# A change to a kernel

A Trainium2 kernel in Tile. Each change is traced through the code before it is run; then its result is given, and at the end why.

## The inputs

From the reference program:

~~~python
D_MODEL = 1024
BATCH = 1
SEQ = 2048
DEPTH = 1
MIX_WIDTH = D_MODEL
HEAD_DIM = 64
RWKV_WIDTH = MIX_WIDTH // 2
ATTN_WIDTH = MIX_WIDTH - RWKV_WIDTH
RWKV_HEADS = RWKV_WIDTH // HEAD_DIM
ATTN_HEADS = ATTN_WIDTH // HEAD_DIM
DECAY_LORA = 64
AAA_LORA = 64
GATE_LORA = 128
DILATED_PAIRS = ((128, 1), (512, 4), (2048, 16))
ATTN_BLOCK = 128
D_FF = -(-8 * D_MODEL // (3 * 256)) * 256
NORM_EPS = 1e-6
GN_EPS = 64e-5
RWKV_SHIFT_COLS = 3 * RWKV_WIDTH + DECAY_LORA + AAA_LORA + GATE_LORA
IN_COLS = RWKV_SHIFT_COLS + 3 * ATTN_WIDTH
kernel_name = 'hybrid_rwkv7_dilated_attn'
_first_inputs = setup_inputs
_narrow_inputs = setup_inputs
~~~

The reference program's inputs, by name, type and shape:

~~~text
x: float32 [1, 2048, 1024]
mix_norm_g: float32 [1, 1024]
w_in: float32 [1, 1024, 3328]
mu_shift: float32 [1, 1792]
decay_w0: float32 [1, 512]
decay_w2: float32 [1, 64, 512]
iclr_a0: float32 [1, 512]
iclr_a2: float32 [1, 64, 512]
gate_g2: float32 [1, 128, 512]
k_k: float32 [1, 512]
k_a: float32 [1, 512]
r_k: float32 [1, 8, 64]
ln_x_w: float32 [1, 512]
ln_x_b: float32 [1, 512]
attn_out_g: float32 [1, 512]
w_out: float32 [1, 1024, 1024]
ffn_norm_g: float32 [1, 1024]
w_gate: float32 [1, 1024, 2816]
w_up: float32 [1, 1024, 2816]
w_down: float32 [1, 2816, 1024]
final_norm_g: float32 [1024]
~~~

## The kernel

This version passes the check below. Parts that the changes do not touch are left out, as marked.

~~~python
import math
from contextlib import ExitStack
import concourse.bass as bass
import concourse.tile as tile
from concourse import mybir
from concourse.masks import make_identity
from concourse._compat import with_exitstack
F32 = mybir.dt.float32
F32R = mybir.dt.float32r
BF16 = mybir.dt.bfloat16
AF = mybir.ActivationFunctionType
ALU = mybir.AluOpType
AX = mybir.AxisListType
PSUM = bass.MemoryType.PSUM
DRAM = bass.MemoryType.DRAM
P = 128
S = 2048
D = 1024
KT = D // P
W = 512
HEADS = 8
HD = 64
TB = 512
NB = S // TB
CH = 64
NCH = TB // CH
NT = TB // P
NPAIR = W // P
D_FF = 2816
FT = D_FF // P
EPS = 1e-6
GN_EPS = 64e-5
LOGC = -0.5 * math.exp(-0.5)
SHIFT_TILES = 14
BR = ((128, 1), (512, 4), (2048, 16))
NEG = -1.0e30
def f32(ap):
    return ap.bitcast(F32)
# ... lines 39 to 66 left out
):
# ... lines 68 to 71 left out
    out2 = out[0]
    w_in2 = w_in[0]
    def dump(name, ap, idx=None):
        if name in dbg:
            dst = dbg[name] if idx is None else dbg[name][idx]
            nc.sync.dma_start(out=dst, in_=ap)
    dram = ctx.enter_context(tc.tile_pool(name="dram", bufs=1, space=DRAM))
    qT = dram.tile([W, S], F32, name="qT")
    kT = dram.tile([W, S], F32, name="kT")
    vN = dram.tile([S, HEADS, HD + 1], F32, name="vN")
    yA = dram.tile([S, W], F32, name="yA")
    cst = ctx.enter_context(tc.tile_pool(name="cst", bufs=1))
    ident = cst.tile([P, P], F32, name="ident")
    make_identity(nc, ident)
    neg_half = cst.tile([P, 16], F32, name="neg_half")
    nc.gpsimd.memset(neg_half, -0.5)
    amask = cst.tile([P, 2 * P], BF16, name="amask")
    mask4 = cst.tile([P, P // 4, 4], BF16, name="mask4")
    def build_masks():
        res = cst.tile([P, 4], F32, name="res")
        nc.vector.tensor_reduce(out=res, in_=ident.rearrange("p (a c) -> p c a", c=4), axis=AX.X, op=ALU.max)
        nc.vector.tensor_scalar(out=res, in0=res, scalar1=-1.0, scalar2=-NEG, op0=ALU.add, op1=ALU.mult)
        nc.vector.tensor_copy(out=mask4, in_=res.unsqueeze(1).to_broadcast([P, P // 4, 4]))
        nc.gpsimd.memset(amask, 0.0)
        m4 = mask4.rearrange("p a c -> p (a c)")
        for m, sign in ((amask[:, 0:P], 1), (amask[:, P:], -1), (m4, -1)):
            nc.gpsimd.affine_select(
                out=m, in_=m, pattern=[[sign, P]], base=0, channel_multiplier=-sign,
                compare_op=ALU.is_ge, fill=NEG,
            )
# ... lines 102 to 112 left out
    vec = cst.tile([P, nrow], F32, name="vec")
    col = {}
    at_ = 0
    for name, _, n in rows:
# ... lines 117 to 119 left out
    def rms_inv(pool, ss, scale, eps, who):
        n = ss.shape[-1]
        t = pool.tile([P, n], F32, name=f"{who}_t", bufs=2)
        nc.vector.tensor_scalar(out=t, in0=ss, scalar1=scale, scalar2=eps, op0=ALU.mult, op1=ALU.add)
        r = pool.tile([P, n], F32, name=f"{who}_r", bufs=2)
        nc.gpsimd.tensor_tensor(out=r, in0=t, in1=neg_half[:, :n], op=ALU.pow)
        return r
    def drive(dense, messy, done=(), hand_over=False, rest=True):
        debt, wait = 0.0, None
        for req in messy:
            if wait in done:
                wait = None
            if isinstance(req, tuple):
                while req not in done:
                    next(dense)
                debt = 0.0
                continue
            debt += req
            while debt > 0:
                cost = next(dense, None) if wait is None else 0.0
                if cost is None and hand_over:
                    return
                if isinstance(cost, tuple):
                    if cost not in done:
                        wait = cost
                    continue
                if wait or cost is None:
                    debt = 0.0
                    break
                debt -= cost
        if rest:
            for _ in dense:
                pass
    class Weights:
        def __init__(self, pool, srcs, raw_bufs, bufs):
            self.pool, self.srcs, self.raw_bufs, self.bufs = pool, srcs, raw_bufs, bufs
            self.raw, self.ready, self.loaded, self.split = [], [], 0, 0
        def load(self):
            if self.loaded < len(self.srcs):
                src = self.srcs[self.loaded]
                raw = self.pool.tile([P] + list(src.shape[1:]), F32, name="wraw", tag="wraw", bufs=self.raw_bufs)
                nc.sync.dma_start(out=raw, in_=src)
                self.raw.append(raw)
                self.loaded += 1
        def halve(self):
            if self.split < len(self.srcs):
# ... lines 166 to 168 left out
                hi = self.pool.tile(list(raw.shape), F32R, name="whi", tag="whi", bufs=self.bufs)
                nc.scalar.copy(out=hi, in_=raw)
                lo = self.pool.tile(list(raw.shape), F32R, name="wlo", tag="wlo", bufs=self.bufs)
# ... lines 172 to 174 left out
                while self.loaded < self.split + self.raw_bufs - 1 and self.loaded < len(self.srcs):
                    self.load()
        def take(self):
            while len(self.ready) < self.bufs - 1 and self.split < len(self.srcs):
                self.halve()
            return self.ready.pop(0)
    def three(ps, lhs, rhs, first, last):
        nc.tensor.matmul(ps, lhsT=lhs[0], rhs=rhs[0], start=first, stop=False)
        nc.tensor.matmul(ps, lhsT=lhs[0], rhs=rhs[1], start=False, stop=False)
        nc.tensor.matmul(ps, lhsT=lhs[1], rhs=rhs[0], start=False, stop=last)
    STEP = 0.65
    X_LEAD = 5
    EARLY = 60
    Y_LAT0 = 5.0
    Y_LAT = 8.0
    F_COST = 3.0, 1.0, 1.0, 0.0, 0.0
    A_TAIL, A_START, A_FIRST, A_REST, HOLD = 0.5, 0.6, 1.14, 2.0, 1.6
    rwkv_ctx, proj_ctx = ExitStack(), ExitStack()
    chp = rwkv_ctx.enter_context(tc.tile_pool(name="chp", bufs=1, side="right"))
    ps_c = rwkv_ctx.enter_context(tc.tile_pool(name="ps_c", bufs=2, space=PSUM, side="right"))
    ps_y = rwkv_ctx.enter_context(tc.tile_pool(name="ps_y", bufs=1, space=PSUM, side="right"))
    sp = proj_ctx.enter_context(tc.tile_pool(name="sp", bufs=1))
    ps_d = proj_ctx.enter_context(tc.tile_pool(name="ps_d", bufs=2, space=PSUM))
    ps_t = proj_ctx.enter_context(tc.tile_pool(name="ps_t", bufs=2, space=PSUM))
    mgb = sp.tile([P, D], F32, name="mgb")
    nc.scalar.dma_start(out=mgb, in_=mix_norm_g[0:1].to_broadcast([P, D]))
    ones64 = chp.tile([P, CH], F32, name="ones64")
    maskS = chp.tile([P, CH], F32, name="maskS")
    maskI = chp.tile([P, CH], F32, name="maskI")
    headsel = sp.tile([P, 2], F32, name="headsel")
    reset = sp.tile([P, TB], BF16, name="reset")
    g2 = chp.tile([P, W], F32, name="g2")
    wa2 = sp.tile([P, W], F32, name="wa2")
    lnw = chp.tile([P, W], F32, name="lnw")
    lnb = chp.tile([P, W], F32, name="lnb")
    omu = sp.tile([P, SHIFT_TILES], F32, name="omu")
    w0h = sp.tile([P, NPAIR], F32, name="w0h")
    a0h = sp.tile([P, NPAIR], F32, name="a0h")
    kkh_c = sp.tile([P, NPAIR], F32, name="kkh_c")
    kah = sp.tile([P, NPAIR], F32, name="kah")
    kam = sp.tile([P, NPAIR], F32, name="kam")
    carry = sp.tile([P, SHIFT_TILES], F32, name="carry")
    def constants():
        vrow = chp.tile([nrow, P], F32, name="vrow", tag="xs", bufs=1)
        at = 0
        for _, src, n in rows:
# ... lines 221 to 241 left out
        vps = ps_t.tile([P, 512], F32, name="vps", tag="t")
        nc.tensor.transpose(vps[:, :nrow], vrow, ident[:nrow, :nrow])
        nc.vector.tensor_copy(out=vec, in_=vps[:, :nrow])
        for o, src, mul, add in (
            (omu, "mu", -1.0, 1.0), (w0h, "w0", 0.5, 0.0), (a0h, "a0", 0.5, 0.0), (kkh_c, "kk", 0.5, 0.0),
            (kah, "ka", 0.5, 0.0), (kam, "ka", -0.5, 1.0),
        ):
            nc.vector.tensor_scalar(out=o, in0=col[src], scalar1=mul, scalar2=add, op0=ALU.mult, op1=ALU.add)
    def new_suv():
        return chp.tile([P, NPAIR, 2, HD], F32, name="suv", bufs=4)
    ORDER = [12, 0, 4, 1, 5, 2, 6, 3, 7, 8, 9, 10, 11, 13, 22, 23, 24, 25] + list(range(14, 22))
# ... lines 253 to 260 left out
    got, done = {}, set()
    def load_x(b, i):
        rows_ = slice(b * TB + i * P, b * TB + (i + 1) * P)
        if i < 2:
            xt = sp.tile([P, 2, W], F32, name="xt", bufs=2)
            nc.sync.dma_start(out=xt, in_=x2[rows_, :].rearrange("p (h c) -> p h c", h=2))
            return [xt[:, 0], xt[:, 1]]
        halves = []
        for h, tag in enumerate((("L", "tmp"), ("Pi", "ta"))[i - 2]):
            xt = sp.tile([P, W], F32, name=f"xt_{tag}", tag=tag)
            nc.sync.dma_start(out=xt, in_=x2[rows_, h * W : (h + 1) * W])
            halves.append(xt)
        return halves
    def norm_in(halves):
        junk = sp.tile([P, 2, W], BF16, name="junk", tag="rse")
        ss = sp.tile([P, 2], F32, name="ss", bufs=2)
# ... lines 277 to 279 left out
        inv = rms_inv(sp, ss[:, 0:1], 1.0 / D, EPS, "mn")
        def scale():
            for h in range(2):
                pin(nc.vector.scalar_tensor_tensor(
                    out=halves[h], in0=halves[h], scalar=inv, in1=mgb[:, h * W : (h + 1) * W],
                    op0=ALU.mult, op1=ALU.mult,
                ))
        return scale
    def dense_in():
# ... lines 289 to 293 left out
        h_hi = sp.tile([P, KT, TB], F32R, name="h_hi")
        h_lo = sp.tile([P, KT, TB], F32R, name="h_lo")
        def turn_x(i, kq):
            pt = ps_t.tile([P, 4, P], F32, name="pt", tag="t")
            for k in range(4):
                nc.tensor.transpose(pt[:, k, :], xts[i][kq][:, k * P : (k + 1) * P], ident)
            sl = (slice(None), slice(kq * 4, kq * 4 + 4), slice(i * P, (i + 1) * P))
            nc.scalar.copy(out=h_hi[sl], in_=pt)
            nc.vector.tensor_tensor(out=h_lo[sl], in0=pt, in1=f32(h_hi[sl]), op=ALU.subtract)
# ... lines 303 to 307 left out
        for b in range(nblocks):
            t0 = b * TB
            for at, ct in enumerate(ORDER):
# ... lines 311 to 315 left out
                pd = ps_d.tile([P, TB], F32, name="pd", tag="d")
# ... lines 317 to 332 left out
                if ct < SHIFT_TILES:
# ... lines 334 to 337 left out
                    m = sp.tile([P, TB + 1], F32, name="mshift", bufs=1)
                    nc.vector.tensor_copy(out=m[:, 0:1], in_=carry[:, ct : ct + 1])
                    nc.scalar.activation(out=m[:, 1:], in_=pd, func=AF.Copy, scale=col["mu"][:, ct : ct + 1])
                    o = pool.tile([P, TB], F32, name=name, bufs=bufs)
                    nc.vector.scalar_tensor_tensor(
# ... lines 343 to 345 left out
                    if ct == 12:
                        nc.scalar.activation(out=o[0:HD, :], in_=o[0:HD, :], func=AF.Tanh)
                    elif ct == 13:
                        nc.scalar.activation(out=o, in_=o, func=AF.Tanh, scale=0.5)
                        nc.vector.tensor_scalar(out=o, in0=o, scalar1=0.5, scalar2=0.5, op0=ALU.mult, op1=ALU.add)
                    got[b, ct] = o
                else:
                    o = sp.tile([P, TB], F32, name="qkv", bufs=1)
# ... lines 354 to 358 left out
                    else:
                        def turn_v(o=o, ct=ct, t0=t0):
                            pt = ps_t.tile([P, NT, P], F32, name="pv", tag="t")
                            for i in range(NT):
                                nc.tensor.transpose(pt[:, i, :], o[:, i * P : (i + 1) * P], ident)
                            o2 = sp.tile([P, NT, 2, HD + 1], F32, name="vn", bufs=1)
                            nc.gpsimd.memset(o2[:, :, :, HD : HD + 1], 1.0)
                            nc.scalar.copy(out=o2[:, :, :, 0:HD], in_=pt.rearrange("p i (h d) -> p i h d", d=HD))
                            h0 = (ct - 22) * 2
                            nc.scalar.dma_start(
                                out=vN[t0 : t0 + TB, h0 : h0 + 2, :].rearrange("(i p) h d -> p i (h d)", p=P),
                                in_=o2.rearrange("p i h d -> p i (h d)"),
                            )
                        later.append(turn_v)
                done.add((b, ct))
    def rwkv():
        suv_next = new_suv()
        nc.gpsimd.memset(suv_next[0:HD, :, 0, :], 0.0)
        nc.gpsimd.memset(suv_next[HD:P, :, 1, :], 0.0)
        for b in range(nblocks):
# ... lines 379 to 381 left out
            bon = chp.tile([P, NT, HEADS], F32, name="bon", bufs=1)
            pc = chp.tile([P, NCH, NPAIR], F32, name="pc", bufs=2)
            Wt, BKT, front = [], [], {}
            TAB = chp.tile([P, NPAIR * NCH, CH], F32, name="TAB")
            def start_pair(j):
                js = slice(j * P, (j + 1) * P)
                r, kx = got[b, j], got[b, 4 + j]
                zp = ps_t.tile([P, TB], F32, name="zp", tag="t")
                nc.tensor.matmul(zp, lhsT=wa2[0:HD, js], rhs=xwa[0:HD, :], start=True, stop=True)
                L = sp.tile([P, TB], F32, name="L")
                nc.scalar.activation(out=L, in_=zp, func=AF.Tanh, scale=0.5, bias=w0h[:, j : j + 1])
                ap_ = ps_t.tile([P, TB], F32, name="ap_", tag="t")
                nc.tensor.matmul(ap_, lhsT=wa2[HD:P, js], rhs=xwa[HD:P, :], start=True, stop=True)
                odd = j % 2
                ta = (chp if odd else sp).tile(
                    [P, TB], F32, name="ta", tag="bv" if odd else "ta", bufs=2 if odd else 1
                )
                nc.scalar.activation(out=ta, in_=ap_, func=AF.Tanh, scale=0.5, bias=a0h[:, j : j + 1])
                ksq = chp.tile([P, TB], F32, name="ksq", tag="sq")
                nc.scalar.activation(out=ksq, in_=kx, func=AF.Square, scale=col["kk"][:, j : j + 1])
                nc.vector.tensor_scalar(out=L, in0=L, scalar1=1.0, scalar2=None, op0=ALU.add)
                nc.vector.tensor_tensor_scan(out=L, data0=reset, data1=L, initial=0.0, op0=ALU.mult, op1=ALU.add)
                yield Y_SQ
                npz = ps_t.tile([P, NT, 2], F32, name="npz", tag="t")
# ... lines 406 to 409 left out
                n2 = sp.tile([P, NT, 2], F32, name="n2")
                nc.vector.tensor_scalar(out=n2, in0=npz, scalar1=1e-24, scalar2=None, op0=ALU.max)
                rs = sp.tile([P, NT, 2], F32, name="rs")
                nc.gpsimd.tensor_tensor(
                    out=rs.rearrange("p a b -> p (a b)"), in0=n2.rearrange("p a b -> p (a b)"),
                    in1=neg_half[:, : NT * 2], op=ALU.pow,
                )
                Pd = sp.tile([P, NCH, CH + 1], F32, name="Pd")
                nc.gpsimd.memset(Pd[:, :, 0:1], 1.0)
                nc.scalar.activation(
                    out=Pd[:, :, 1:], in_=L.rearrange("p (c t) -> p c t", t=CH), func=AF.Exp, scale=LOGC
                )
                Pi = (chp if odd else sp).tile([P, TB], F32, name="Pi", tag="y" if odd else "Pi", bufs=1)
                nc.scalar.activation(out=Pi, in_=L, func=AF.Exp, scale=-LOGC)
                nc.gpsimd.tensor_scalar(
                    out=pc[:, :, j : j + 1], in0=Pd[:, :, CH : CH + 1], scalar1=1.0, scalar2=None, op0=ALU.mult
                )
                yield Y_F
                rse = sp.tile([P, NT * 2, HD], F32, name="rse", tag="rse")
# ... lines 429 to 431 left out
                Wj = chp.tile([P, NCH, 5, CH], F32, name=f"W{j}")
                BK = chp.tile([P, NCH, 2, CH], F32, name="BK", tag="big4", bufs=2)
                tmp = sp.tile([P, TB], F32, name="tmp")
# ... lines 435 to 455 left out
            for j in range(NPAIR):
                rse, Pd, Pi, ta, Wj, BK, tmp = front.pop(j)
                kx = got[b, 4 + j]
                Wt.append(Wj)
                rsb = ps_t.tile([P, TB], F32, name="rsb", tag="t")
                for i in range(NT):
# ... lines 462 to 464 left out
                kkh = sp.tile([P, TB], F32, name="kkh")
# ... lines 466 to 488 left out
                bp = ps_t.tile([P, NT, 2], F32, name="bp", tag="t")
# ... lines 490 to 495 left out
                for e in range(2):
                    es = slice(e * HD, (e + 1) * HD)
                    ks = slice((1 - e) * HD, (2 - e) * HD)
                    for c0 in range(0, NCH, 4):
                        tp = ps_t.tile([P, 4, 2, CH], F32, name="tp", tag="t")
# ... lines 501 to 519 left out
                BTj = chp.tile([P, NCH, P], F32, name=f"BKT{j}")
                BKT.append(BTj)
                for c0 in range(0, NCH, 4):
                    tp = ps_t.tile([P, 4, P], F32, name="tp2", tag="t")
# ... lines 524 to 530 left out
            UT = chp.tile([P, 32, 32], F32, name="UT", tag="big4", bufs=2)
            NU = NPAIR * NCH
            nc.vector.transpose(out=UT.rearrange("p s t -> p t s"), in_=TAB[:, :, 0:32].rearrange("p u t -> p t u"))
            yield UT_WAIT
            M = chp.tile([P, 32, 32], F32, name="M", tag="big4", bufs=2)
            nc.gpsimd.memset(M, 0.0)
            nc.gpsimd.memset(M.rearrange("p a b -> p (a b)")[:, 0 : 1024 : 33], 1.0)
            for s in range(31):
                n, w = 31 - s, s + 1
                up = chp.tile([P, 256], F32, name="up", tag="xs", bufs=1)
# ... lines 541 to 549 left out
            M1 = chp.tile([P, NU, 32], F32, name="M1")
# ... lines 551 to 558 left out
            for g in range(0, NU, U2):
                qp = ps_c.tile([P, U2, 32], F32, name="qp", tag="c")
# ... lines 561 to 571 left out
            for g in range(0, NU, U2):
                mp = ps_c.tile([P, U2, 32], F32, name="mp", tag="c")
# ... lines 574 to 586 left out
            V = [got[b, 8 + j] for j in range(NPAIR)]
            suv, bvs, side = {}, {}, []
            def take_v(i):
                vp_ = ps_c.tile([P, NPAIR, 2, HD], F32, name="vp_", tag="c")
# ... lines 591 to 598 left out
                def bonus():
                    bv = chp.tile([P, HEADS, HD], F32, name="bv", bufs=2)
                    pin(nc.vector.tensor_tensor(
                        out=bv, in0=vp_.rearrange("p j e d -> p (j e) d"),
                        in1=bon[:, i, :].unsqueeze(2).to_broadcast([P, HEADS, HD]), op=ALU.mult,
                    ))
                    bvf = bv.rearrange("p h d -> p (h d)")
                    nc.gpsimd.tensor_tensor(out=bvf, in0=bvf, in1=lnb, op=ALU.add)
                    bvs[i] = bv
                return bonus
            def norm_out(i, ye, bv):
                y = chp.tile([P, HEADS, HD], F32, name="y", bufs=1)
                for e in range(2):
                    nc.scalar.copy(out=y[:, e : HEADS : 2, :], in_=ye[e])
                mean = chp.tile([P, HEADS], F32, name="mean")
# ... lines 614 to 619 left out
                sq = chp.tile([P, HEADS, HD], F32, name="sq")
                nc.scalar.activation(out=sq, in_=y, func=AF.Square)
                yield
                var = chp.tile([P, HEADS], F32, name="var")
# ... lines 624 to 634 left out
                gp = ps_c.tile([P, W], F32, name="gp", tag="c")
# ... lines 636 to 639 left out
            def aside():
                if side and next(side[0], "end") == "end":
                    side.pop(0)
            take_v(0)()
            yield CH_V
            for c in range(NCH):
# ... lines 646 to 648 left out
                if q == 0:
                    ye = [ps_y.tile([P, NPAIR, HD], F32, name=f"y{e}") for e in range(2)]
                xp = ps_c.tile([P, NPAIR, HD], F32, name="xp", tag="c")
# ... lines 652 to 657 left out
                xs = chp.tile([P, NPAIR, HD], F32, name="xs", tag="xs", bufs=1)
                with tc.high_priority(EARLY):
                    nc.scalar.copy(out=xs, in_=xp)
                s0p = chp.tile([P, NPAIR, HD], F32, name="s0p")
                for e in range(2):
# ... lines 663 to 667 left out
                    for j in range(NPAIR):
                        nc.tensor.matmul(
                            ye[e][qs, j, :], lhsT=Wt[j][es, c, 4, :], rhs=now[es, j, e, :],
                            start=(j == 0), stop=False, skip_group_check=True,
                        )
                aside()
                yield CH_X
                up_ = ps_c.tile([P, NPAIR, HD], F32, name="up_", tag="c")
# ... lines 676 to 687 left out
                s_ps = ps_c.tile([P, NPAIR, HD], F32, name="s_ps", tag="c")
# ... lines 689 to 694 left out
                st = chp.tile([P, NPAIR, HD], F32, name="st")
# ... lines 696 to 708 left out
                for e in range(2):
                    for j in range(NPAIR):
                        nc.tensor.matmul(
                            ye[e][qs, j, :], lhsT=Wt[j][:, c, 2 * e + 1, :], rhs=now[:, j, e, :],
                            start=False, stop=True, skip_group_check=True,
                        )
                if bonus:
                    bonus()
                if q == 1:
                    side.append(norm_out(i, ye, bvs.pop(i)))
                aside()
                yield CH_S
# ... lines 721 to 723 left out
    UT_WAIT, INV_STEP, MERGE_WAIT, CH_STEP = 2.0, 0.9, 2.0, 1.3
    CH_V, CH_X, CH_U, CH_S, MERGE_STEP = 3.0, 1.3, 1.6, 1.3, 1.3
    Y_XWA, Y_KX, Y_SQ, Y_F, Y_G, Y_A, Y_C, Y_L, Y_T = 1.5, 2.0, 1.9, 3.0, 2.4, 1.5, 2.2, 6.0, 0.8
    heads_a = rwkv()
    drive(dense_in(), heads_a, done, hand_over=True)
    proj_ctx.close()
    OW = HD + 2
    OA = HD + 1
    R3 = BR[2][1]
    yB = dram.tile([S, W], F32, name="yB")
    x1p = dram.tile([S, D], F32, name="x1p")
    o2D = dram.tile([S, HEADS, OW], F32, name="o2D")
    o3A = dram.tile([TB, HEADS, OW], F32, name="o3A")
    o3B = dram.tile([S - TB, HEADS, OW], F32, name="o3B")
    ap = ctx.enter_context(tc.tile_pool(name="ap", bufs=1, reuse_waits="tile"))
    ps_s = ctx.enter_context(tc.tile_pool(name="ps_s", bufs=2, space=PSUM, reuse_waits="tile"))
    ps_p = ctx.enter_context(tc.tile_pool(name="ps_p", bufs=1, space=PSUM, reuse_waits="tile"))
    ps_o = ctx.enter_context(tc.tile_pool(name="ps_o", bufs=1, space=PSUM, reuse_waits="tile"))
    aog = ap.tile([P, W], F32, name="aog")
    nc.scalar.dma_start(out=aog, in_=attn_out_g[0:1].to_broadcast([P, W]))
    def split_q(hi, raw):
        nc.scalar.copy(out=hi, in_=raw)
        nc.vector.tensor_tensor(out=hi[HD:P], in0=raw[HD:P], in1=f32(hi[HD:P]), op=ALU.subtract)
    def split_k(hi, lo, raw):
        nc.scalar.copy(out=hi, in_=raw)
        nc.vector.tensor_tensor(out=lo, in0=raw, in1=f32(hi), op=ALU.subtract)
    def load_dup(dst, src):
        nc.sync.dma_start(out=dst[0:HD], in_=src)
        nc.sync.dma_start(out=dst[HD:P], in_=src)
    def chain_(*gens):
        for g in gens:
            yield from g
    class Unit:
        def __init__(self, group, nk, jobs, after=None):
            self.group, self.nk, self.jobs, self.after = group, nk, jobs, after
            self.n = len(group)
        def scores(self):
            n, nk = self.n, self.nk
            self.mxs = [ap.tile([P, n, 1], F32, name=f"mx{n}", tag="mxs", bufs=8) for _ in self.jobs]
            self.prs = [ap.tile([P, n, nk], F32, name=f"pr{nk}", tag="pr", bufs=5) for _ in self.jobs]
            ps = ps_s.tile([P, n, nk], F32, name="s_att", tag="s")
            for g, (q, kh, kl) in enumerate(self.group):
                nc.tensor.matmul(ps[:, g, :], lhsT=q, rhs=kh, start=True, stop=False)
                nc.tensor.matmul(ps[:, g, :], lhsT=q, rhs=kl, start=False, stop=True)
            for (mask, _, _), pr, mx in zip(self.jobs, self.prs, self.mxs):
                for g in range(n):
                    nc.vector.tensor_tensor_reduce(
                        out=pr[:, g, :], in0=ps[:, g, :], in1=mask, scale=-0.125, scalar=-NEG,
                        op0=ALU.add, op1=ALU.min, accum_out=mx[:, g],
                    )
                for g in range(n):
                    nc.scalar.activation(out=pr[:, g, :], in_=pr[:, g, :], func=AF.Exp, scale=-1.0, bias=mx[:, g])
        def turned(self, j):
            n, kbs, pr = self.n, self.nk // P, self.prs[j]
            pt = ps_p.tile([P, n, kbs, P], F32, name="pt_att", tag="p")
            for g in range(n):
                for kb in range(kbs):
                    nc.tensor.transpose(pt[:, g, kb, :], pr[:, g, kb * P : (kb + 1) * P], ident)
            pts = ap.tile([P, n, kbs, P], F32, name="pts", tag="pts", bufs=2)
            cp = (nc.scalar.copy, nc.vector.tensor_copy)[turns[0] % 2]
            turns[0] += 1
            cp(out=pts, in_=pt)
            return self, j, pts
        def values(self, j, pts):
            n, kbs = self.n, self.nk // P
            _, vb, o = self.jobs[j]
            po = ps_o.tile([P, n, OA], F32, name="po", tag="o")
# ... lines 791 to 798 left out
            nc.gpsimd.tensor_copy(out=o[:, :, OA:OW], in_=self.mxs[j])
            if self.after and j == len(self.jobs) - 1:
                self.after()
            yield ATT
    turns = [0]
    def flow(units, ahead=2):
        waiting, ready = [], []
        def last():
            v = ready.pop(0)
            yield from v[0].values(*v[1:])
        def one():
            u = waiting.pop(0)
            if isinstance(u, tuple):
                if ready:
                    yield from last()
                done.add(u)
                return
            for j in range(len(u.jobs)):
                now = u.turned(j)
                yield ATT
                if ready:
                    yield from last()
                ready.append(now)
        for u in units:
            if callable(u):
                for step in u():
                    if waiting and step is not False:
                        yield from one()
                continue
# ... lines 828 to 830 left out
            if not isinstance(u, tuple):
                u.scores()
                yield ATT
            waiting.append(u)
            if len(waiting) > ahead:
                yield from one()
            for g in list(sides):
                cost = next(g, None)
                if cost is None:
                    sides.remove(g)
                elif cost:
                    yield cost
        while waiting:
            yield from one()
        while ready:
            yield from last()
        for g in sides:
            yield from g
    oo1s = {}
    oo2 = ap.tile([P, NT, HEADS, OW], F32, name="oo2")
    NK = R3 * P
    q_all = ap.tile([P, NK], F32R, name="q_all")
    k_all = ap.tile([P, 2, NK], F32R, name="k_all")
    rk_all = ap.tile([P, 2 * TB], F32, name="rk_all")
    sides, spare = [], []
    def heads_of(head, prep, second, after):
        for h in range(HEADS):
            nxt = None
            if h + 1 < HEADS:
                second[h + 1] = h % 2 == 0 and bool(spare)
                nxt = prep(h + 1)
            elif after:
                nxt = after()
                next(nxt)
# ... lines 865 to 868 left out
            if nxt and beside:
                if nxt in sides:
                    sides.remove(nxt)
                for _ in nxt:
                    pass
            elif nxt:
                yield lambda nxt=nxt: nxt
    def attention(b):
# ... lines 877 to 879 left out
        nb = 2 if b else 1
        n1, n2 = TB + lead, TB + back
        vs, raws, cur, second = {}, {}, {}, {0: False}
        def out1():
            if b > 1:
                return oo1s[1]
            if b not in oo1s:
                oo1s[b] = ap.tile([P, NT, HEADS, OW], F32, name="oo1", tag="oo1", bufs=1)
            return oo1s[b]
        def load_v(hp):
            h2 = slice(hp * 2, hp * 2 + 2)
            vv = ap.tile([P, 13, 2, OA], F32, name="vv", tag="v", bufs=2)
            v1 = vv[:, 0 : NT + 1]
            nc.sync.dma_start(
                out=v1[:, 1 - lead // P :], in_=vN[t0 - lead : t0 + TB, h2, :].rearrange("(n i) h d -> i n h d", i=P)
            )
            v2 = vv[:, NT + 1 :].rearrange("p (n r) h d -> p n r h d", n=2)
            for nn in range(1 - back // TB, 2):
                r0 = t0 + (nn - 1) * TB
                nc.sync.dma_start(out=v2[:, nn], in_=vN[r0 : r0 + TB, h2, :].rearrange("(i r) h d -> i r h d", r=4))
            vs[hp] = v1, v2
        def load_qk(h):
            hs = slice(h * HD, (h + 1) * HD)
            rq = ap.tile([P, TB], F32, name="rq", tag="rq", bufs=2)
            load_dup(rq, qT[hs, t0 : t0 + TB])
            load_dup(rk_all[:, TB - back :], kT[hs, t0 - back : t0 + TB])
            raws[h] = rq
        def prep(h):
            rq = raws.pop(h)
            if second[h]:
                kh, kl = spare[0][:, 0, 0 : n1 + n2], spare[0][:, 1, 0 : n1 + n2]
            else:
                kh, kl = k_all[:, 0, 0 : n1 + n2], k_all[:, 1, 0 : n1 + n2]
            if second[h] and not b:
                qq = spare[0].rearrange("p a n -> p (a n)")[:, n1 + n2 : n1 + n2 + 2 * TB]
            else:
                qq = q_all[:, (h % 2) * 2 * TB : (h % 2 + 1) * 2 * TB]
# ... lines 917 to 928 left out
            yield 0.0
            yield False
            if h % 2 and h + 1 < HEADS:
                load_v((h + 1) // 2)
            yield False
        def head(h):
            q1, kh1, kl1, q2, kh2, kl2 = cur.pop(h)
            v1, v2 = vs[h // 2]
            hl = h % 2
            for m0, m1 in ((0, 1), (1, 3), (3, 4)) if b == 0 else ((0, 2), (2, 4)):
                two = b > 0 or m0 > 0
                nk = 2 * P if two else P
                group, vb = [], []
                for m in range(m0, m1):
                    ks = slice(lead + m * P - nk + P, lead + (m + 1) * P)
                    group.append((q1[:, m * P : (m + 1) * P], kh1[:, ks], kl1[:, ks]))
                    vb.append([v1[:, n, hl, :] for n in range(m if two else m + 1, m + 2)])
                yield Unit(group, nk, [(amask[:, 2 * P - nk :], vb, out1()[:, m0:m1, h, :])])
            def keep_pair():
                h2 = slice(h - 1, h + 1)
                nc.scalar.dma_start(
                    out=o2D[t0 : t0 + TB, h2].rearrange("(i r) h w -> i r h w", r=4), in_=oo2[:, :, h2]
                )
                if b or h + 1 < HEADS:
                    sides.append(combine(b, h // 2))
            if b == 0:
                o3 = ap.tile([P, NT, OW], F32, name="o3a", bufs=2)
                vb = [[v2[:, 1, r, hl, :]] for r in range(4)]
                def keep():
                    nc.scalar.dma_start(out=o3A[:, h, :].rearrange("(i r) w -> i r w", r=4), in_=o3)
                    if hl:
                        keep_pair()
# ... lines 961 to 973 left out
        def first():
            load_qk(0)
            load_v(0)
            yield 0.0
            yield from prep(0)
        return first, lambda after: heads_of(head, prep, second, after)
    def branch3():
        qs, ks, v3s, cur, second, q2nd = [], [], {}, {}, {0: False}, {}
        qtodo = [(h, b) for h in range(HEADS) for b in range(NB)]
        ktodo = list(qtodo)
        n = TB // R3
        o3 = oo2.rearrange("p a h w -> p (a h w)").rearrange("p (r h w) -> p r h w", r=R3, h=2)
        def load_q():
            if qtodo:
                h, b = qtodo.pop(0)
                rq = ap.tile([P, TB], F32, name="rq3", tag="rq", bufs=2)
                load_dup(rq, qT[h * HD : (h + 1) * HD, b * TB : (b + 1) * TB])
                qs.append(rq)
        def load_k():
            if ktodo:
                h, b = ktodo.pop(0)
                rk = rk_all[:, (b % 2) * TB : (b % 2 + 1) * TB]
                load_dup(rk, kT[h * HD : (h + 1) * HD, b * TB : (b + 1) * TB])
                ks.append(rk)
        def load_v3(hp):
            v3s[hp] = ap.tile([P, R3, 2, OA], F32, name="v3", tag="v", bufs=2)
            nc.sync.dma_start(
                out=v3s[hp], in_=vN[:, hp * 2 : hp * 2 + 2, :].rearrange("(i r) h d -> i r h d", r=R3)
            )
        def prep(h):
            kk = (spare[0] if second[h] else k_all).rearrange("p a (r i) -> p a r i", r=R3)
            for b in range(NB):
                ns = slice(b * n, (b + 1) * n)
                split_k(kk[:, 0, :, ns], kk[:, 1, :, ns], ks.pop(0).rearrange("p (i r) -> p r i", r=R3))
# ... lines 1008 to 1010 left out
            if h == 3:
                yield ("comb", 0)
                q2nd[0] = ap.tile([P, NK], F32R, name="q2nd", tag="oo1", bufs=1)
                done.add(("gb",))
            q3 = (q2nd[0] if second[h] else q_all).rearrange("p (r i) -> p r i", r=R3)
            for b in range(NB):
                split_q(q3[:, :, b * n : (b + 1) * n], qs.pop(0).rearrange("p (i r) -> p r i", r=R3))
                load_q()
# ... lines 1019 to 1027 left out
            def keep():
                i0 = TB // R3
                nc.scalar.dma_start(
                    out=o3B[:, h - 1 : h + 1, :].rearrange("(i r) h w -> i r h w", r=R3), in_=o3[i0:]
                )
# ... lines 1033 to 1039 left out
        def first():
            q2nd[0] = fp.tile([P, NK], F32R, name="q1st", tag="gb", bufs=1)
            for _ in range(2):
                load_q()
                load_k()
            load_v3(0)
            yield 0.0
            yield from prep(0)
        return first, lambda after: heads_of(head, prep, second, after)
    def heads_b():
        nonlocal ATT
        parts = attention(0), branch3(), attention(1), attention(2), attention(3)
        for _, cost in zip(parts[0][0](), F_COST):
            yield cost
        for n, (_, units) in enumerate(parts):
            yield from units(parts[n + 1][0] if n + 1 < len(parts) else None)
            if n == 0:
                yield ("att", 0)
                ATT = A_FIRST
            if n == 2:
                spare.clear()
                ATT = A_REST
    def combine(b, hp, cost=None, gap=1):
# ... lines 1063 to 1066 left out
        c2 = ap.tile([P, NT, 2, OW], F32, name="c2", bufs=1)
        nc.sync.dma_start(out=c2, in_=o2D[ts_, hs].rearrange("(i p) h w -> p i h w", p=P))
        c3 = ap.tile([P, NT, 2, OW], F32, name="c3", bufs=1)
        src = o3A[:, hs] if b == 0 else o3B[(b - 1) * TB : b * TB, hs]
        nc.sync.dma_start(out=c3, in_=src.rearrange("(i p) h w -> p i h w", p=P))
        for _ in range(gap + 1):
            yield cost or ATT
        parts = (o1, c2, c3)
        mx = ap.tile([P, NT, 2], F32, name="mx")
        pin(nc.vector.tensor_tensor(out=mx, in0=o1[:, :, :, OA], in1=c2[:, :, :, OA], op=ALU.min))
        pin(nc.vector.tensor_tensor(out=mx, in0=mx, in1=c3[:, :, :, OA], op=ALU.min))
        ew = ap.tile([P, 3, NT, 2], F32, name="ew")
        for k in range(3):
            nc.vector.tensor_tensor(out=ew[:, k], in0=parts[k][:, :, :, OA], in1=mx, op=ALU.subtract)
        pin(nc.scalar.activation(out=ew, in_=ew, func=AF.Exp, scale=-1.0))
        yield cost or ATT
        for k in (2, 1, 0):
# ... lines 1084 to 1091 left out
        nsq = c3[:, :, :, 0:HD]
        nc.scalar.activation(out=nsq, in_=o1[:, :, :, 0:HD], func=AF.Square)
        yield cost or ATT
        ssq = ap.tile([P, NT, 2], F32, name="ssq")
        nc.vector.tensor_reduce(out=ssq, in_=nsq, axis=AX.X, op=ALU.add)
        nc.vector.tensor_scalar(out=ssq, in0=ssq, scalar1=1.0 / HD, scalar2=None, op0=ALU.mult)
        d2 = ap.tile([P, NT, 2], F32, name="d2")
        nc.vector.tensor_tensor(out=d2, in0=o1[:, :, :, HD], in1=o1[:, :, :, HD], op=ALU.mult)
        nc.vector.scalar_tensor_tensor(out=d2, in0=d2, scalar=EPS, in1=ssq, op0=ALU.mult, op1=ALU.add)
        flat = "p i h -> p (i h)"
        nc.gpsimd.tensor_tensor(
            out=ssq.rearrange(flat), in0=d2.rearrange(flat), in1=neg_half[:, : NT * 2], op=ALU.pow
        )
        yield cost or ATT
# ... lines 1106 to 1117 left out
        if hp == NPAIR - 1:
            done.add(("comb", b))
        yield cost or ATT
    ATT = A_TAIL
    attn = flow(heads_b())
    drive(attn, heads_a, done, hand_over=True, rest=False)
    for _ in heads_a:
        pass
    rwkv_ctx.close()
    fp = ctx.enter_context(tc.tile_pool(name="fp", bufs=1, side="right", reuse_waits="tile"))
    ps_f = ctx.enter_context(tc.tile_pool(name="ps_f", bufs=4, space=PSUM, side="right", reuse_waits="tile"))
    WIDE = "a_lo", 6
    spare.append(fp.tile([P, 2, R3 * P], F32R, name="k2nd", tag="x1", bufs=2))
    CHUNKS = ((0, 6), (6, 12), (12, 17), (17, 22))
    LO, HI = range(0, 4), range(4, 8)
    def piece_k(src, fs, half):
        return src[half * 512 : (half + 1) * 512, fs].rearrange("(k p) n -> p k n", p=P)
    srcs = []
    def list_out(ks):
        for dh in range(2):
            for k in ks:
                srcs.append(w_out[0][k * P : (k + 1) * P, dh * 512 : (dh + 1) * 512])
    def list_down(f0, f1, dh):
        for f in range(f0, f1):
            srcs.append(w_down[0][f * P : (f + 1) * P, dh * 512 : (dh + 1) * 512])
    for _ in range(NB):
        list_out(LO)
    list_out(HI)
    for b in range(NB):
        for c, (f0, f1) in enumerate(CHUNKS):
            for f in range(f0, f1):
                for src in (w_gate[0], w_up[0]):
                    for half in range(2):
                        srcs.append(piece_k(src, slice(f * P, (f + 1) * P), half))
            list_down(f0, f1, 0)
            if c == len(CHUNKS) - 1 and b + 1 < NB:
                list_out(HI)
            list_down(f0, f1, 1)
    wf = Weights(fp, srcs, 2, 3)
    def new_h():
        return (
            fp.tile([P, KT, TB], F32R, name="fh_hi", bufs=1),
            fp.tile([P, KT, TB], F32R, name="fh_lo", bufs=1),
        )
    def turn_half(src, h, i, kq, free=False):
        pt = (ps_f.tile([P, 4, P], F32, name="ptf", tag="f") if free
              else ps_s.tile([P, 4, P], F32, name="ptf", tag="s"))
        for k in range(4):
            nc.tensor.transpose(pt[:, k, :], src[:, k * P : (k + 1) * P], ident)
        sl = (slice(None), slice(kq * 4, kq * 4 + 4), slice(i * P, (i + 1) * P))
        nc.scalar.copy(out=h[0][sl], in_=pt)
        nc.vector.tensor_tensor(out=h[1][sl], in0=pt, in1=f32(h[0][sl]), op=ALU.subtract)
    def take_y(b, src, kq, y, hold, ring=("yt", 2), lat=5.0, free=False):
        tag, bufs = ring
        loaded = []
        ahead = 1 if bufs == 2 else NT
        for n in range(NT + ahead):
            if n < NT:
                yt = fp.tile([P, W], F32, name="yt", tag=tag, bufs=bufs)
                nc.sync.dma_start(out=yt, in_=src[b * TB + n * P : b * TB + (n + 1) * P])
                loaded.append(yt)
            if n == ahead - 1:
                yield lat
# ... lines 1181 to 1183 left out
    def new_x1(b, src):
        x1 = fp.tile([P, NT, D], F32, name="x1", bufs=2)
        for i in range(NT):
            nc.sync.dma_start(out=x1[:, i], in_=src[b * TB + i * P : b * TB + (i + 1) * P, :])
        return x1
    def out_proj(x1, y, ks):
        for dh in range(2):
            ds_ = slice(dh * 512, (dh + 1) * 512)
            acc = [ps_f.tile([P, 512], F32, name="acc", tag="f") for _ in range(NT)]
            for n, k in enumerate(ks):
                wh = wf.take()
                for i in range(NT):
                    ts = slice(i * P, (i + 1) * P)
                    three(acc[i], (y[0][:, k, ts], y[1][:, k, ts]), wh, n == 0, n == len(ks) - 1)
                    yield STEP
            for i in range(NT):
                nc.vector.tensor_tensor(out=x1[:, i, ds_], in0=x1[:, i, ds_], in1=acc[i], op=ALU.add)
    def normed(x1, b, h, hold):
        loaded = []
        for i in range(NT + 1):
            if i < NT:
                junk = fp.tile([P, D], BF16, name="fjunk", tag="th", bufs=1)
                ss = fp.tile([P, 1], F32, name="fss", bufs=2)
                nc.scalar.activation(out=junk, in_=x1[:, i], func=AF.Square, accum_out=ss)
                inv = rms_inv(fp, ss, 1.0 / D, EPS, "fn")
            for kq in range(2):
                if loaded:
                    turn_half(*loaded.pop(0))
                if i < NT:
                    cs = slice(kq * W, (kq + 1) * W)
                    ht = fp.tile([P, W], F32, name="ht", tag="yt", bufs=2)
                    nc.vector.scalar_tensor_tensor(
                        out=ht, in0=x1[:, i, cs], scalar=inv, in1=gb[0][:, 0, cs], op0=ALU.mult, op1=ALU.mult
                    )
                    loaded.append((ht, h, i, kq))
                yield hold
            if i < NT:
                dump("x1", x1[:, i], slice(b * TB + i * P, b * TB + (i + 1) * P))
    def gate_up(h, f, act):
        pg = ps_f.tile([P, TB], F32, name="pg", tag="f")
        pu = ps_f.tile([P, TB], F32, name="pu", tag="f")
        for ps in (pg, pu):
            for half in range(2):
                wh = wf.take()
                for k in range(4):
                    kk = half * 4 + k
                    three(ps, (wh[0][:, k, :], wh[1][:, k, :]), (h[0][:, kk, :], h[1][:, kk, :]), kk == 0, kk == KT - 1)
                    yield STEP
        th = fp.tile([P, TB], F32, name="th", tag="th", bufs=1)
        nc.scalar.activation(out=th, in_=pg, func=AF.Tanh, scale=0.5)
        nc.vector.scalar_tensor_tensor(out=th, in0=th, scalar=1.0, in1=pg, op0=ALU.add, op1=ALU.mult)
        nc.vector.scalar_tensor_tensor(out=th, in0=th, scalar=0.5, in1=pu, op0=ALU.mult, op1=ALU.mult)
        a_hi = fp.tile([P, TB], F32R, name="a_hi", bufs=6)
        nc.scalar.copy(out=a_hi, in_=th)
        a_lo = fp.tile([P, TB], F32R, name="a_lo", bufs=6)
        nc.vector.tensor_tensor(out=a_lo, in0=th, in1=f32(a_hi), op=ALU.subtract)
        act.append((a_hi, a_lo))
    def down(x1, act, dh):
        ds_ = slice(dh * 512, (dh + 1) * 512)
        acc = [ps_f.tile([P, 512], F32, name="acc", tag="f") for _ in range(NT)]
        for n, a in enumerate(act):
            wh = wf.take()
            for i in range(NT):
                ts = slice(i * P, (i + 1) * P)
                three(acc[i], (a[0][:, ts], a[1][:, ts]), wh, n == 0, n == len(act) - 1)
                yield STEP
        for i in range(NT):
            nc.vector.tensor_tensor(out=x1[:, i, ds_], in0=x1[:, i, ds_], in1=acc[i], op=ALU.add)
    def finish(x1, b):
        for i in range(NT):
            junk = fp.tile([P, D], BF16, name="fjunk", tag="th", bufs=1)
            ss = fp.tile([P, 1], F32, name="fss", bufs=2)
            nc.scalar.activation(out=junk, in_=x1[:, i], func=AF.Square, accum_out=ss)
            inv = rms_inv(fp, ss, 1.0 / D, EPS, "ln")
            nc.vector.scalar_tensor_tensor(out=x1[:, i], in0=x1[:, i], scalar=inv, in1=gb[0][:, 1], op0=ALU.mult, op1=ALU.mult)
            nc.sync.dma_start(out=out2[b * TB + i * P : b * TB + (i + 1) * P, :], in_=x1[:, i])
            yield 0.0
    x1s, hs_, gb = {}, {}, []
    def mix(main, side, every, lead=0):
        n = -lead
        for cost in main:
            yield cost
            n += 1
            if n > 0 and n % every == 0:
                extra = next(side, None)
                if extra is not None:
                    yield extra
        for cost in side:
            yield cost or 0.1
    def reach(mark):
        while mark not in done:
            yield 0.0
    def put_by(b, y, ks, mark=None):
        for dh in range(2):
            ds_ = slice(dh * 512, (dh + 1) * 512)
            xts = []
            for i in range(NT):
                xt = fp.tile([P, W], F32, name="xh", tag="a_hi", bufs=6)
                nc.sync.dma_start(out=xt, in_=x2[b * TB + i * P : b * TB + (i + 1) * P, ds_])
                xts.append(xt)
            acc = [ps_f.tile([P, 512], F32, name="acc", tag="f") for _ in range(NT)]
            for n, k in enumerate(ks):
                wh = wf.take()
                for i in range(NT):
                    ts = slice(i * P, (i + 1) * P)
                    three(acc[i], (y[0][:, k, ts], y[1][:, k, ts]), wh, n == 0, n == len(ks) - 1)
                    yield STEP
            for i, xt in enumerate(xts):
                nc.vector.tensor_tensor(out=xt, in0=xt, in1=acc[i], op=ALU.add)
                nc.gpsimd.dma_start(out=x1p[b * TB + i * P : b * TB + (i + 1) * P, ds_], in_=xt)
        done.add(mark)
    def start(y):
        wf.load()
        yield from take_y(0, yA, 0, y, 0.6, WIDE, Y_LAT0, True)
        x1s[0] = new_x1(0, x2)
        yield from mix(out_proj(x1s[0], y, LO), take_y(1, yA, 1, y, 0.6, WIDE), 3)
        yield from mix(put_by(1, y, HI), take_y(2, yA, 0, y, 0.6, WIDE), 3)
    def start_b(y):
        side = chain_(
            take_y(3, yA, 1, y, 0.6, WIDE), reach(("att", 0)), combine(0, NPAIR - 1, 0.2, 6), reach("low"),
            take_y(0, yB, 0, y, 0.6, WIDE, Y_LAT),
        )
        yield from mix(chain_(put_by(2, y, LO, "low"), put_by(3, y, HI)), side, 2)
        yield ("gb",)
        gb.append(fp.tile([P, 2, D], F32, name="gb", tag="gb", bufs=1))
        nc.sync.dma_start(out=gb[0][:, 0], in_=ffn_norm_g[0:1].to_broadcast([P, D]))
        nc.sync.dma_start(out=gb[0][:, 1], in_=final_norm_g.unsqueeze(0).to_broadcast([P, D]))
        yield from out_proj(x1s[0], y, LO)
        hs_[0] = new_h()
        yield from normed(x1s[0], 0, hs_[0], HOLD)
    def chunks(b, last):
        x1 = x1s[b]
        fin = finish(x1s[b - 1], b - 1) if b and not last else iter(())
        for c in (len(CHUNKS) - 1,) if last else range(len(CHUNKS) - 1):
            f0, f1 = CHUNKS[c]
            act = []
            for f in range(f0, f1):
                yield from mix(gate_up(hs_[b], f, act), fin, 8)
            nb = b + 1
            if last and nb < NB:
                y = new_h()
                yield ("comb", nb)
                x1s[nb] = new_x1(nb, x1p)
                yield from mix(down(x1, act, 0), take_y(nb, yB, 0, y, 0.4), 3)
                yield from out_proj(x1s[nb], y, LO)
                hs_[nb] = new_h()
                yield from mix(down(x1, act, 1), normed(x1s[nb], nb, hs_[nb], 0.4), 1, 8)
            else:
                yield from down(x1, act, 0)
                yield from down(x1, act, 1)
    def end():
        yield from finish(x1s[NB - 1], NB - 1)
    ATT = A_START
    y01 = new_h()
    dense = [start(y01), start_b(y01)]
    for b in range(NB):
        dense += [chunks(b, False), chunks(b, True)]
    drive(chain_(*dense, end()), attn, done)
_INS = ["x", "mix_norm_g", "w_in", "mu_shift", "decay_w0", "decay_w2", "iclr_a0", "iclr_a2", "gate_g2",
        "k_k", "k_a", "r_k", "ln_x_w", "ln_x_b", "attn_out_g", "w_out", "ffn_norm_g", "w_gate", "w_up",
        "w_down", "final_norm_g"]
_OUTS = [((1, 2048, 1024), "float32")]
def kernel(**inputs):
    import numpy as _np
    import concourse.bacc as _bacc
    import concourse.tile as _tile
    from concourse import mybir as _mybir
    from concourse.bass_utils import run_bass_kernel_spmd as _run
    nc = _bacc.Bacc("TRN2", target_bir_lowering=False, num_devices=1)
    arrays, args = {}, []
    for name in _INS:
        a = _np.ascontiguousarray(inputs[name])
        arrays[f"in_{name}_dram"] = a
        args.append(nc.dram_tensor(f"in_{name}_dram", a.shape, _mybir.dt.from_np(a.dtype), kind="ExternalInput").ap())
    for i, (shape, dtype) in enumerate(_OUTS):
        dt = _mybir.dt.from_np(_np.dtype(dtype))
        args.append(nc.dram_tensor(f"out_{i}_dram", shape, dt, kind="ExternalOutput").ap())
    with _tile.TileContext(nc) as tc:
        tile_hybrid_layer(tc, *args)
    r = _run(nc, [arrays], core_ids=[0])
    return r.results[0]["out_0_dram"]
~~~

## The check

Each version is built for the chip and then run in the instruction-level simulator with its race detector on. The run must end, and the outputs must be finite and agree with the reference within bounds. A version can fail by a data race, a semaphore race, a deadlock, NaN or inf, wrong values, a read of memory that it has not written, or a refusal by the build. The simulator fills memory that was never written with NaN and refuses most reads of bytes that still belong to an earlier tile. Tile gives a tile its slot at its first write; tiles of one tag take their slots in the order in which the code first writes them, while other ready work may be reordered; a deadlock over slots is found when the kernel is built. The race detector takes semaphore waits and drains, with what follows from them, as order. Queue order serves between TensorE's matmuls and transposes, except in the row-tile case below; on another engine it does not order a compute instruction's write after an earlier compute instruction's read, whatever the distance. It also counts as data races, when nothing orders them, two engines on one PSUM bank and 32-partition quadrant, reads included; two matmuls from different row tiles of one tiling mode into one bank and quadrant; and two Pool instructions in which different Q7 cores both read or both write the same 16 partitions, the cores being counted from each operand's start partition. A wait on an engine's compute instruction covers its earlier compute instructions. Most reads of SBUF or PSUM bytes last written under another tensor's name are refused, padding included.

## Change 1, to the kernel above

~~~diff
--- before.py
+++ after.py
@@ -1258,7 +1258,51 @@
             nc.vector.scalar_tensor_tensor(out=x1[:, i], in0=x1[:, i], scalar=inv, in1=gb[0][:, 1], op0=ALU.mult, op1=ALU.mult)
             nc.sync.dma_start(out=out2[b * TB + i * P : b * TB + (i + 1) * P, :], in_=x1[:, i])
             yield 0.0
-    x1s, hs_, gb = {}, {}, []
+    def first_half(x1):
+        ss0.append(fp.tile([P, NT], F32, name="ss0"))
+        for i in range(NT):
+            junk = fp.tile([P, W], BF16, name="fjunk", tag="th", bufs=1)
+            x0 = x1[:, i, 0:W]
+            nc.scalar.activation(out=junk, in_=x0, func=AF.Square, accum_out=ss0[0][:, i : i + 1])
+            nc.gpsimd.tensor_tensor(out=x0, in0=x0, in1=gb[0][:, 1, 0:W], op=ALU.mult)
+            yield 0.0
+        nc.vector.tensor_scalar(
+            out=ss0[0], in0=ss0[0], scalar1=1.0 / D, scalar2=EPS, op0=ALU.mult, op1=ALU.add
+        )
+        yield 0.0
+    def down_last(x1, act, b):
+        acc = [ps_f.tile([P, 512], F32, name="acc", tag="f") for _ in range(NT)]
+        n2 = len(act) - 2
+        for n, a in enumerate(act[:n2]):
+            wh = wf.take()
+            for i in range(NT):
+                ts = slice(i * P, (i + 1) * P)
+                three(acc[i], (a[0][:, ts], a[1][:, ts]), wh, n == 0, False)
+                yield STEP
+        two = [(a, wf.take()) for a in act[n2:]]
+        for i in range(NT):
+            ts = slice(i * P, (i + 1) * P)
+            for n, (a, wh) in enumerate(two):
+                three(acc[i], (a[0][:, ts], a[1][:, ts]), wh, False, n == 1)
+                yield STEP
+            rows_ = slice(b * TB + i * P, b * TB + (i + 1) * P)
+            x0, xh = x1[:, i, 0:W], x1[:, i, W:]
+            nc.vector.tensor_tensor(out=xh, in0=xh, in1=acc[i], op=ALU.add)
+            junk = fp.tile([P, W], BF16, name="fjunk", tag="th", bufs=1)
+            ss = fp.tile([P, 1], F32, name="fss", bufs=2)
+            nc.scalar.activation(out=junk, in_=xh, func=AF.Square, accum_out=ss)
+            inv = fp.tile([P, 1], F32, name="inv", bufs=2)
+            nc.vector.tensor_scalar(
+                out=inv, in0=ss, scalar1=1.0 / D, scalar2=ss0[0][:, i : i + 1], op0=ALU.mult, op1=ALU.add
+            )
+            nc.gpsimd.tensor_tensor(out=inv, in0=inv, in1=neg_half[:, 0:1], op=ALU.pow)
+            nc.scalar.mul(x0, x0, inv)
+            nc.sync.dma_start(out=out2[rows_, 0:W], in_=x0)
+            nc.vector.scalar_tensor_tensor(
+                out=xh, in0=xh, scalar=inv, in1=gb[0][:, 1, W:], op0=ALU.mult, op1=ALU.mult
+            )
+            nc.sync.dma_start(out=out2[rows_, W:], in_=xh)
+    x1s, hs_, gb, ss0 = {}, {}, [], []
     def mix(main, side, every, lead=0):
         n = -lead
         for cost in main:
@@ -1328,17 +1372,18 @@
                 yield from out_proj(x1s[nb], y, LO)
                 hs_[nb] = new_h()
                 yield from mix(down(x1, act, 1), normed(x1s[nb], nb, hs_[nb], 0.4), 1, 8)
+            elif last:
+                yield from down(x1, act, 0)
+                yield from mix(down_last(x1, act, b), first_half(x1), 2)
             else:
                 yield from down(x1, act, 0)
                 yield from down(x1, act, 1)
-    def end():
-        yield from finish(x1s[NB - 1], NB - 1)
     ATT = A_START
     y01 = new_h()
     dense = [start(y01), start_b(y01)]
     for b in range(NB):
         dense += [chunks(b, False), chunks(b, True)]
-    drive(chain_(*dense, end()), attn, done)
+    drive(chain_(*dense), attn, done)
 _INS = ["x", "mix_norm_g", "w_in", "mu_shift", "decay_w0", "decay_w2", "iclr_a0", "iclr_a2", "gate_g2",
         "k_k", "k_a", "r_k", "ln_x_w", "ln_x_b", "attn_out_g", "w_out", "ffn_norm_g", "w_gate", "w_up",
         "w_down", "final_norm_g"]
~~~

### Trace

1. The diff in order.
   - New `first_half(x1)`: tile `ss0` [128,4] in `fp`, `fjunk` [128,512] BF16 on tag `th`. It squares `x1[:, i, 0:W]` with `accum_out` into an `ss0` column, multiplies that half in place by `gb[0][:, 1, 0:W]` on Pool, and finally scales `ss0`.
   - New `down_last(x1, act, b)`: four `acc` tiles (tag `f`), weight takes, an epilogue per row tile with `fjunk`, `fss`, new `inv` (bufs 2), and two output DMAs per row tile.
   - `ss0` list added beside `gb`.
   - `chunks`: an `elif last` branch, reached only for b = 3.
   - `end()` and its `finish(x1s[3], 3)` are removed.

2. Is `ss0` complete before `down_last` reads it? Chunk (17, 22) gives 5 entries in `act`, so `n2 = 3`. The first loop yields 3·4 = 12 times. `mix(..., 2)` starts with n = 0 and steps the side at n = 2, 4, 6, 8, 10. Those five steps run i = 0, 1, 2, 3 and then the `tensor_scalar` on `ss0`. The first use of `ss0[0]` follows yield 14 at the earliest (12, then two for i = 0). All four columns have been written and the scaling traced by then. The list itself is bound before either of these generators runs.

3. Is the first half of `x1` final when squared? `yield from down(x1, act, 0)` runs to its end first, including its four adds into `x1[:, i, 0:512]`. `down_last` touches only `W:` with adds. The square reads the half and Pool's multiply then overwrites it. This is a write after read across ScalarE and Pool on a pool tile, which Tile's access tracking turns into a wait. The product by gain happens after the square, so the sum uses the unscaled values.

4. Arithmetic. `ss0 = sum0/1024 + EPS`, then `inv = sum1/1024 + ss0[:, i]`, then power -0.5: the inverse root of the mean square over 1024 columns plus EPS. The low half becomes `x0·g·inv`, the high half `xh·inv·g` with `gb[0][:, 1, W:]`. Both equal the old `finish` up to rounding order. EPS enters once.

5. Weights. Does holding two weight pairs deadlock over `whi`/`wlo` with bufs 3? `take` fills `ready` to 2, then pops. On entry `ready = [w0]`. Take w0 halves w1; take w1 halves w2; take w2 halves w3. In `two`, take w3 halves w4, whose slot is that of w1; the w1 matmuls (12 of them) are already traced and depend on nothing later. Take w4 finds `split == len(srcs)` and pops without halving. Only w3 and w4 are live alongside w2's finished slot, so no cycle arises. The sources end with `list_down(17, 22, 1)`, so w0..w4 are the dh = 1 rows for f = 17..21, in the order of `act`. The inside of `halve` is partly left out; the printed allocation and counters suffice here.

6. Accumulation groups. Each `acc[i]` is [128,512] F32, 2048 bytes, one bank. `three(..., n == 0, False)` starts each at n = 0 only. In the second loop `first` is False, and `last` is true at n = 1. Each bank receives 5·3 = 15 matmuls. A group interleaves with others in other banks only, so one group's start cannot clear another's bits, which the Trainium skill's PSUM page ties to the bank and quadrants.

7. Does reading `acc[0]` collide with the matmuls of `acc[1]`? They lie in separate tiles, hence separate banks. VectorE's add for i is after the last matmul of i by data dependency. No later tile of tag `f` is requested, and the four earlier `acc` tiles are released by the adds of `down(x1, act, 0)`.

8. Tag `th`, bufs 1. Users are the last `th` of `gate_up`, then `fjunk` tiles. Each junk is written by a single activation directly after its tile call and never read. For the fifth `gate_up` its `th` readers (`a_hi`, `a_lo`) are traced earlier. Side and main `fjunk` tiles do not overlap in code order: the side has ended before main makes its first. Size 1024 bytes fits a 2048-byte slot.

9. `inv`, bufs 2. Writers: VectorE, then Pool in place. Readers: `nc.scalar.mul` and VectorE's `scalar_tensor_tensor`. At i = 2 the slot of i = 0 is reused; its two readers are traced and depend on nothing traced later. `fss` follows ScalarE write, VectorE read, likewise. The Pool power reads and writes the same partitions from start 0, so each Q7 core stays on its own 16.

10. Operand legality. `tensor_scalar` mixes an immediate with a [128,1] F32 scalar; the scalar operand page allows an immediate or a per-partition operand. Pool's `mult` has all operands in SBUF. `nc.scalar.mul(x0, x0, inv)` takes a per-partition scale: ScalarE takes scale as a [128,1] pointer, and the kernel already uses `AF.Copy` with such a scale. Could the helper refuse a tile instead of a number? Nothing printed shows a type restriction, while tiles are passed directly as scalars elsewhere; this remains a small risk. All F32 SBUF starts are multiples of 4 bytes.

11. Stores. For i = 0..3 rows are 1536 + 128·i; columns 0:512 come from `x0` after the scalar multiply, 512:1024 from `xh` after the vector multiply. All eight pieces cover block 3 once. Blocks 0..2 still get `finish` through `fin` in `chunks(b, False)` for b = 1..3. The last epilogue runs when `mix` resumes `down_last` after its final yield, so row tile 3 is not dropped. The drained side adds nothing.

12. `gb[0]` is live: its two DMAs fill both rows in `start_b`, and nothing printed takes tag `gb` later. The `drive` loop treats 0.0 as a cost, not as None, so the zero yields do not end it.

13. Space. `ss0` and two `inv` slots add about 3·32 = 96 bytes per partition; the total cannot be formed from the printed lines.

14. Weighing. No fault was found. The riskiest new access is Pool's in-place gain on `x1[:, i, 0:W]` beside the remaining accumulation; it closes because the remaining adds use `x1[:, i, W:]` and `down(x1, act, 0)` has ended. Residual doubt is the scale argument of `nc.scalar.mul` and the unseen space margin. The forecast is that it passes.

Verdict before the run: it passes the check (chance of passing: 90 in 100).

### Result

The version passed the check.

## Why change 1 passed

A near version read memory that it had not written, or went out of bounds:

~~~text
RuntimeError: Attempt to read data for sbuf tensor ss0_28524 (id: 4475) accessed memory that's potentially conflicting with
  - gn_t_10506 (line 122, id: 1578)
~~~

From that version to this one:

~~~diff
--- before.py
+++ after.py
@@ -1375,5 +1375,5 @@
             elif last:
                 yield from down(x1, act, 0)
-                yield from mix(down_last(x1, act, b), first_half(x1), 6)
+                yield from mix(down_last(x1, act, b), first_half(x1), 2)
             else:
                 yield from down(x1, act, 0)
~~~

The fragile place is tracing order: `down_last` reads `ss0[0][:, i : i + 1]`, which `first_half` must already have written, scaled and given its EPS. The code decides this: `mix` steps the side only when `n % every == 0`, and Tile can only order a read after writes traced before it.

`act` has 5 entries, so `down_last` yields 12 times, then twice per row tile, 20 in all. Its reads of `ss0` are traced after yields 14, 16, 18 and 20. `first_half` needs five steps: four columns, then the `tensor_scalar` over all of `ss0`. With `every` = 2 they come at n = 2, 4, 6, 8 and 10, so all are traced before the first read.

With 6 they come at n = 6, 12 and 18 only. Columns 0, 1 and 2 are then written before their reads, though not yet scaled. Column 3 is still unwritten when the fourth epilogue reads it after yield 20; the drain `for cost in side` comes later. The message names `ss0_28524` over bytes of `gn_t_10506`: the unwritten part still belongs to an earlier tile. It names no column; column 3 is likely. Had that read been let through, the unscaled columns would also give a wrong `inv`; not run.

On a chip. No chip run of this version is shown, and a pass in the simulator leaves that open.

The trace in hindsight. The forecast was right. Step 2 decided it: 12 yields, side steps at n = 2, 4, 6, 8, 10, first `ss0` read after yield 14, all confirmed on recount. Step 14 ranked Pool's in-place gain as riskiest, while the near version broke at the `ss0` order that step 2 had closed.

Step 5 leaned on the partly left-out `halve`, step 10 guessed about `nc.scalar.mul` taking a tile, and step 13 could form no space total. The pass settles that the build accepts the scale argument, that the new tiles fit, and that two held weight pairs do not deadlock.

To carry over. When one generator writes tiles that another reads and `mix` interleaves them, count the side's steps, any final scaling step included, against the main's yields before its first read. Tile cannot order a read after a write that the code traces later.
